# Gated attention and feed-forward block, then two sparse-attention and convolution layers

A Trainium2 kernel in Tile, and a series of changes to it. Each change is traced through the code, then its result is given.

The kernel runs one block of attention, gates and feed-forward, then a loop over `l` of two layers that join top-k attention with a 31-tap convolution. Weights stream through `load_w`, which splits them into high and low parts, and `gemm_tile` accumulates three products per k tile in a PSUM tile. In each layer the gates `sza` and `sz` are the halves of `gz`; `c` holds four convolution slices, the first `NDVE` computed by the vector engine from `u2` and the rest by `conv_pe` through the DRAM tile `ud`. Most large tiles are one-slot tags of the pool `sp`, so a tile takes over the bytes of the tag's earlier tile. Tile derives its waits for data from the order in which the code reads and writes each tile.

## The inputs

The reference program's inputs, by name, type and shape:

~~~text
x: float32 [1, 256, 1024]
meta_tokens: float32 [16, 1024]
w_in: float32 [1, 1024, 6720]
b_gate: float32 [1, 2048]
lb_logits: float32 [2, 1024]
hg_norm_g: float32 [1, 128]
w_hg_o: float32 [1, 1024, 1024]
q_a_norm_g: float32 [1, 256]
w_q_b: float32 [1, 256, 1536]
kv_a_norm_g: float32 [1, 256]
w_kv_b: float32 [1, 256, 2048]
w_mla_o: float32 [1, 1024, 1024]
w_out: float32 [1, 1024, 1024]
mix_pre_g: float32 [1, 1024]
mix_post_g: float32 [1, 1024]
ffn_pre_g: float32 [1, 1024]
ffn_post_g: float32 [1, 1024]
w_ffn_in: float32 [1, 1024, 5632]
w_ffn_out: float32 [1, 2816, 1024]
meta_tokens_2: float32 [16, 1024]
w_in_2: float32 [2, 1024, 4168]
conv_w_2: float32 [2, 31, 512]
conv_b_2: float32 [2, 512]
conv_ln_g_2: float32 [2, 512]
conv_ln_b_2: float32 [2, 512]
w_out_2: float32 [2, 1024, 1024]
post_ln_g_2: float32 [2, 1024]
post_ln_b_2: float32 [2, 1024]
~~~

## The kernel

This version passes the check below. Parts that the changes do not touch are left out, as marked.

~~~python
import math
from contextlib import ExitStack
import numpy as np
import concourse.bass as bass
import concourse.tile as tile
from concourse import mybir
from concourse._compat import with_exitstack
F32 = mybir.dt.float32
F32R = mybir.dt.float32r
BF16 = mybir.dt.bfloat16
I32 = mybir.dt.int32
AF = mybir.ActivationFunctionType
ALU = mybir.AluOpType
AX = mybir.AxisListType
PSUM = bass.MemoryType.PSUM
P = 128
D = 1024
KD = D // P
NM = 16
S = 256
L = NM + S
NH = 8
FH = 2816
KF = FH // P
DIN2 = 4168
CW = 31
PADW = CW - 1
UW = PADW + L + 2
NDVE = 2
ORDER = [4,6,0,2]
TOPK = min(256, L // 4)
EPS = 1e-6
LN_EPS = 1e-5
ALPHA = 4.0 ** 0.25
NEG = -1e30
MARK = -3.4e38
BIGV = 3.0e38
W1 = NM + P
XC = ((NM, P), (NM + P, P))
C_ID = 0
C_B1 = C_ID + 128
C_B2 = C_B1 + W1
C_COS = C_B2 + L
C_SIN = C_COS + L
C_HM = C_SIN + L
C_BM = C_HM + 8
C_DL = C_BM + 16
C_END = C_DL + 32
LEVELS = (0, 1, 2, 4, 8, 16)
PR = {}
_r = 0
for _n, _c in (("mix_pre", 8), ("lb", 16), ("b_gate", 16), ("hg_norm", 1), ("qa", 2), ("kva", 2), ("ffn_pre", 8),
               ("conv_b", 8), ("ln_g", 8), ("ln_b", 8), ("post_g", 16), ("post_b", 16)):
    PR[_n] = _r
    _r += _c
NPR = _r
PARAMS = (("mix_pre", "mix_pre_g"), ("lb", "lb_logits"), ("b_gate", "b_gate"), ("hg_norm", "hg_norm_g"),
          ("qa", "q_a_norm_g"), ("kva", "kv_a_norm_g"), ("ffn_pre", "ffn_pre_g"), ("conv_b", "conv_b_2"),
          ("ln_g", "conv_ln_g_2"), ("ln_b", "conv_ln_b_2"), ("post_g", "post_ln_g_2"), ("post_b", "post_ln_b_2"))
C_CW = NPR
C_WV = C_CW + 2 * 4 * CW
C_PRM = C_WV + 2 * P
def weight_plan():
    def by_cols(name, layer, starts, width=P):
        return [(name, layer, ((c, c + width),), 0, KD) for c in starts]
    def by_rows(name, layer, kt):
        return [(name, layer, ((hf * 512, hf * 512 + 512),), k, 2) for hf in range(2) for k in range(0, kt, 2)]
    p = by_cols("w_in", 0, list(range(0, 4608, P)) + list(range(4672, 6720, P))) + by_cols("w_in", 0, [4608], 64)
    p += [("w_kv_b", 0, ((512 * i, 512 * i + 512),), 0, 2) for i in range(4)]
# ... lines 70 to 74 left out
    for l in range(2):
        p += by_cols("w_in_2", l, range(0, 4096, P)) + by_cols("w_in_2", l, [4096], 72) + by_rows("w_out_2", l, KD)
    return p
def chunk_size(ch):
    return P * ch[4] * sum(b - a for a, b in ch[2])
def pack_weights(inputs):
    parts = []
    for name, layer, cols, k0, kn in weight_plan():
        w = inputs[name][layer][k0 * P:(k0 + kn) * P]
        w = np.concatenate([w[:, a:b] for a, b in cols], axis=1) if len(cols) > 1 else w[:, cols[0][0]:cols[0][1]]
        parts.append(w.reshape(kn, P, -1).transpose(1, 0, 2).reshape(-1))
    return np.concatenate(parts)
def pack_params(inputs):
    cols = [inputs[src].reshape(-1, P).T for _, src in PARAMS]
    cv = inputs["conv_w_2"]
    cols.append(cv.reshape(2, 4 * CW, P).transpose(2, 0, 1).reshape(P, -1))
    pad = np.concatenate([cv, np.zeros((2, 1, 512), cv.dtype)], axis=1)
    cols.append(pad.reshape(2, 8, 4, 4, 4, 32).transpose(2, 5, 0, 3, 4, 1).reshape(P, -1))
    return np.ascontiguousarray(np.concatenate(cols, axis=1))
def const_tables():
    c = np.zeros((P, C_END), np.float32)
    c[:, C_ID:C_ID + P] = np.eye(P, dtype=np.float32)
    q = np.arange(P)[:, None]
    c[:, C_B1:C_B1 + W1] = np.where(np.arange(W1)[None] <= q + NM, 0.0, NEG)
    c[:, C_B2:C_B2 + L] = np.where(np.arange(L)[None] <= q + W1, 0.0, NEG)
    inv = np.float32(1.0) / (np.float32(10000.0) ** (np.arange(0, 64, 2, dtype=np.float32) / np.float32(64)))
    ang = np.arange(L, dtype=np.float32)[None, :] * inv[:, None].astype(np.float32)
# ... lines 102 to 110 left out
    for i, h in enumerate(LEVELS):
        if h == 0:
            m[:, i] = s == t
        else:
            m[:, i] = (s // (2 * h) == t // (2 * h)) & (s % (2 * h) < h) & (t % (2 * h) >= h)
    return c, m
@with_exitstack
def tile_two_blocks(ctx, tc, a, out, dbg=None):
    nc = tc.nc
    V, A, G, T = nc.vector, nc.scalar, nc.gpsimd, nc.tensor
    cp = ctx.enter_context(tc.tile_pool(name="cp", bufs=1))
    sp = ctx.enter_context(tc.tile_pool(name="sp", bufs=1))
    wp = ctx.enter_context(tc.tile_pool(name="wp", bufs=3))
    tp = ctx.enter_context(tc.tile_pool(name="tp", bufs=2))
    sm = ctx.enter_context(tc.tile_pool(name="sm", bufs=2))
    dp = ctx.enter_context(tc.tile_pool(name="dp", bufs=2, space=bass.MemoryType.DRAM))
    pa = ctx.enter_context(tc.tile_pool(name="pa", bufs=4, space=PSUM))
    pm = ctx.enter_context(tc.tile_pool(name="pm", bufs=4, space=PSUM))
    def big(tag, shape, dt=F32, name=None):
        return sp.tile(shape, dt, tag=tag, name=name or tag)
    def tmp(shape, tag, dt=F32, bufs=None, name=None):
        return tp.tile(shape, dt, tag=tag, name=name or tag, bufs=bufs)
    def psa(name="acc"):
        return pa.tile([P, 512], F32, tag="acc", name=name)
    def psm(name="mis"):
        return pm.tile([P, 512], F32, tag="mis", name=name)
    def dump(name, ap):
        if dbg and name in dbg:
            nc.sync.dma_start(dbg[name], ap)
# ... lines 140 to 142 left out
    idt = cp.tile([P, P], F32, name="idt")
# ... lines 144 to 147 left out
    prm = cp.tile([P, C_PRM], F32, name="prm")
    nc.sync.dma_start(prm[:, :NPR], a["prm"][:, :NPR])
    def par(key, i=0, n=1):
        return prm[:, PR[key] + i:PR[key] + i + n]
    ident = idt
    ones = cp.tile([P, 1], F32, name="ones")
    V.memset(ones, 1.0)
    onesln = cp.tile([P, P], F32, name="onesln")
    V.memset(onesln, 1.0 / 512)
    wrm = cp.tile([P, 1], F32, name="wrm")
    A.activation(wrm, ones, AF.Tanh)
    mhalf = cp.tile([P, 8], F32, name="mhalf")
    G.memset(mhalf, -0.5)
    def rsqrt(x, n):
        y = sm.tile([P, 8], F32, tag="rsq", name="rsq", bufs=4)
        G.tensor_tensor(y[:, :n], x, mhalf[:, :n], op=ALU.pow)
        return y
    def spans(N):
        return [(o, min(P, N - o)) for o in range(0, N, P)]
    def col_sums(acc, N):
        ps = psm("cols")
        for c, (o, n) in enumerate(spans(N)):
            T.matmul(ps[:n, c:c + 1], lhsT=acc[:, o:o + n], rhs=ones[:, 0:1], start=True, stop=True)
        return ps
    def affine_cols(ps, N, mul, add):
        x = sm.tile([P, 4], F32, tag="rsx", name="rsx")
        nfull = N // P
        V.tensor_scalar(x[:, :nfull], ps[:, :nfull], mul, add, op0=ALU.mult, op1=ALU.add)
        nt = nfull
        if N % P:
            V.memset(x[:, nfull:nfull + 1], 1.0)
            V.tensor_scalar(x[:N % P, nfull:nfull + 1], ps[:N % P, nfull:nfull + 1], mul, add, op0=ALU.mult, op1=ALU.add)
            nt += 1
        return x[:, :nt], nt
    def bcast(r, N):
        pr = psm("rb")
        for c, (o, n) in enumerate(spans(N)):
            T.matmul(pr[:, o:o + n], lhsT=r[:n, c:c + 1].broadcast_to([n, P]), rhs=ident[:n, :n], start=True, stop=True)
        return pr
    def rstd_b(acc, N, dim, eps):
        x, nt = affine_cols(col_sums(acc, N), N, 1.0 / dim, eps)
        return bcast(rsqrt(x, nt), N)
    def sumsq_init(acc, src, N):
        A.activation(acc[:, :N], src, AF.Square)
    def sumsq_add(acc, src, N):
        sq = tmp([P, L], "sq")
        A.activation(sq[:, :N], src, AF.Square)
        V.tensor_tensor(acc[:, :N], acc[:, :N], sq[:, :N], op=ALU.add)
    def split(H, Lo, src, scale=None):
        if scale is None:
            A.activation(H, src, AF.Copy)
            V.tensor_tensor(Lo, src, H.bitcast(F32), op=ALU.subtract)
        else:
            A.activation(H, src, AF.Copy, scale=scale)
            V.scalar_tensor_tensor(Lo, src, scale, H.bitcast(F32), op0=ALU.mult, op1=ALU.subtract)
    offs, o = {}, 0
    for ch in weight_plan():
        offs[ch[0], ch[1], ch[2][0][0], ch[3]] = (o, ch)
        o += chunk_size(ch)
    def load_w(name, layer, c0, k0=0):
        o, ch = offs[name, layer, c0, k0]
        n, kt = chunk_size(ch) // P, ch[4]
        raw = wp.tile([P, 1024], F32, tag="wr", name="wr")
        H = wp.tile([P, 1024], F32R, tag="wh", name="wh")
        Lo = wp.tile([P, 1024], F32R, tag="wl", name="wl")
        nc.sync.dma_start(raw[:, :n], a["wpk"][o:o + P * n].rearrange("(p n) -> p n", p=P))
        A.activation(H[:, :n], raw[:, :n], AF.Copy)
        V.tensor_tensor(Lo[:, :n], raw[:, :n], H[:, :n].bitcast(F32), op=ALU.subtract)
        return (H[:, :n].rearrange("p (k m) -> p k m", k=kt), Lo[:, :n].rearrange("p (k m) -> p k m", k=kt))
    def mm3(ps, w, x, start, stop):
        (wH, wL), (xH, xL) = w, x
        T.matmul(ps, lhsT=wH, rhs=xH, start=start, stop=False)
        T.matmul(ps, lhsT=wH, rhs=xL, start=False, stop=False)
        T.matmul(ps, lhsT=wL, rhs=xH, start=False, stop=stop)
    def gemm_tile(w, c0, mc, xk, N):
        ps = psa()
        kt = len(xk)
        H, Lo = load_w(*w, c0)
        for k in range(kt):
            mm3(ps[:mc, :N], (H[:, k], Lo[:, k]), xk[k], k == 0, k == kt - 1)
        return ps[:mc, :N]
    def ktiles(H, Lo, kt, c0, c1):
        return [(H[:, k, c0:c1], Lo[:, k, c0:c1]) for k in range(kt)]
    def mean_sq(src, acc, dim):
        jk = big("s8", [P, D], name="jk")
        A.activation(jk[:src.shape[0], :src.shape[-1]], src, AF.Square, scale=dim ** -0.5, accum_out=acc)
    ms = sm.tile([P, 4], F32, name="ms1")
# ... lines 235 to 254 left out
    cst = cp.tile([P, C_END - C_COS], F32, name="cst")
# ... lines 256 to 263 left out
    lb = cp.tile([P, 6, 8], F32, name="lb")
# ... lines 265 to 276 left out
    hbg = cp.tile([P, 16], F32, name="hbg")
    V.tensor_scalar(hbg, par("b_gate", 0, 16), 0.5, None, op0=ALU.mult)
    gnh = cp.tile([P, 1], F32, name="gnh")
# ... lines 280 to 282 left out
    u_x = ktiles(uH, uL, KD, NM, L)
    def tanh_of(ps, N, bias=0.0):
        t = tmp([P, L], "th", bufs=2)
        A.activation(t[:, :N], ps, AF.Tanh, scale=0.5, bias=bias)
        return t[:, :N]
# ... lines 288 to 306 left out
    identb = cp.tile([P, P], BF16, name="identb")
    V.tensor_copy(identb, ident)
    cbias = cp.tile([P, W1 + L], BF16, name="cbias")
    V.tensor_copy(cbias, cb32)
    bias1, bias2 = cbias[:, :W1], cbias[:, W1:]
    m2T = cp.tile([P, KD, NM], F32, name="m2T")
# ... lines 313 to 339 left out
    def q_update(g, h, tot, off):
        gs = slice(4 * g, 4 * g + 4)
        nb = S // (2 * h)
        qv = Qd[:, gs].rearrange("p h (b two s) -> p h b two s", two=2, s=h)[:, :, :, 1]
        tv = tot[:, gs, off:off + 2 * nb].rearrange("p h (b two) -> p h b two", two=2)[:, :, :, 0]
        if h == 1:
            qv = qv[:, :, :, 0]
            V.tensor_tensor(qv, qv, tv, op=ALU.mult)
        else:
            V.tensor_tensor(qv, qv, tv.unsqueeze(3).broadcast_to([P, 4, nb, h]), op=ALU.mult)
# ... lines 350 to 399 left out
    dump("Amet", Amet)
    def to_tokens(srcT, Vt, g):
        for c, (o, n) in enumerate(XC):
            pt = psm("vtr")
            for j in range(4):
                T.transpose(pt[:, j * P:j * P + P], srcT[:, j, o:o + n], ident)
            A.copy(Vt[:, c, 4 * g:4 * g + 4], pt.rearrange("p (h t) -> p h t", h=4))
    def meta_part(vm, src, g):
        V.tensor_copy(vm[:, 4 * g:4 * g + 4], src[:, :, 0:NM])
    def meta_values(vm, name):
        pt = psm("vmt")
        T.transpose(pt[:, :P], vm, ident)
        Vz = big("vmz", [P, NH, P], name=name)
        V.tensor_tensor(Vz, pt[:, :P].unsqueeze(1).broadcast_to([P, NH, P]),
                        hm.unsqueeze(2).broadcast_to([P, NH, P]), op=ALU.mult)
        return Vz
# ... lines 416 to 426 left out
    for c in range(2):
        mso = sm.tile([P, 8], F32, tag="mso", name="mso")
# ... lines 429 to 447 left out
    dump("on", on)
    def swap_halves(dst, src):
        for b in range(4):
            s = b ^ 1
            nc.scalar.dma_start(dst[32 * b:32 * b + 32], src[32 * s:32 * s + 32])
    lat = big("s15", [P, 8, L], F32R, name="lat")
    def norm_small(c0, g_key, xk, N, i0):
        raw = tmp([P, 2, L], "x2", name="raw")
        acc = tmp([P, L], "nacc")
# ... lines 457 to 514 left out
    swap_halves(qs[:, :, :S], qr[:, :, :S])
    def rope(dst_lo, dst_hi, r, s, W, o):
        cb = cosT[:, o:o + W].unsqueeze(1).broadcast_to([P, 4, W])
        sb = sinT[:, o:o + W].unsqueeze(1).broadcast_to([P, 4, W])
        V.tensor_tensor(r, r, cb, op=ALU.mult)
        G.tensor_tensor(s, s, sb, op=ALU.mult)
        if dst_hi is None:
            V.tensor_tensor(dst_lo, r, s, op=ALU.add)
        else:
            V.tensor_tensor(r, r, s, op=ALU.add)
            A.copy(dst_lo, r[:64])
            A.copy(dst_hi, r[64:])
    rope(qzv[:64, :, 0], qzv[64:, :, 1], qr[:, :, :S], qs[:, :, :S], S, NM)
    def softmax(sc, hd, W, ps, bias):
        T.matmul(ps, lhsT=identb, rhs=bias, start=False, stop=True)
        row = sc[:, hd, :W]
        mx = sm.tile([P, 2], F32, tag="mx", name="mx", bufs=4)
        V.tensor_reduce(mx[:, 0:1], ps, axis=AX.X, op=ALU.max, negate=True)
        A.activation(row, ps, AF.Exp, bias=mx[:, 0:1], accum_out=mx[:, 1:2])
        V.reciprocal(mx[:, 1:2], mx[:, 1:2])
        A.activation(row, row, AF.Copy, scale=mx[:, 1:2])
    P1 = big("s6", [P, NH, W1], name="P1")
    P2 = big("s4", [P, NH, L], name="P2")
    for qt, (pt_, W, bias) in enumerate(((P1, W1, bias1), (P2, L, bias2))):
        for hd in range(NH):
            ps = psm("sc")
            T.matmul(ps[:, :W], lhsT=qn[:, hd, qt * P:qt * P + P], rhs=kn[:, hd, :W], start=True, stop=False)
            T.matmul(ps[:, :W], lhsT=qz[:, hd, qt * P:qt * P + P], rhs=kr[:, :W], start=False, stop=False)
            softmax(pt_, hd, W, ps[:, :W], bias)
    def transpose_p(P1, P2, PTm, mo, PT1, PT2):
        pt = psm("ptm")
        for i, src in enumerate((P1, P2)):
            pmt = tmp([P, NH, NM], "sq", name="pmt")
            A.copy(pmt, src[:, :, 0:NM])
            T.transpose(pt[:, i * P:i * P + P], pmt, ident)
        A.copy(PTm[:, mo:mo + S], pt[:, :S])
        for g in range(2):
            for src, o, dst in ((P1, NM, PT1[:, :, 0:P]), (P2, NM, PT1[:, :, P:S]), (P2, W1, PT2)):
                pt = psm("ptr")
                for j in range(4):
                    T.transpose(pt[:, j * P:j * P + P], src[:, 4 * g + j, o:o + P], ident)
                A.copy(dst[:, 4 * g:4 * g + 4], pt.rearrange("p (h t) -> p h t", h=4))
    PT1 = big("s5", [P, NH, S], name="PT1")
    PT2 = big("s9", [P, NH, P], name="PT2")
    PTm = big("amet", [P, S], name="PTm")
    transpose_p(P1, P2, PTm, 0, PT1, PT2)
    mlH = big("s7", [P, NH, S], F32R, name="mlH")
    mlL = big("s12", [P, NH, S], F32R, name="mlL")
    for hd in range(NH):
        ps = psm("pv")
        T.matmul(ps[:, :S], lhsT=Vl[:, 0, hd], rhs=PT1[:, hd], start=True, stop=False)
        T.matmul(ps[:, P:S], lhsT=Vl[:, 1, hd], rhs=PT2[:, hd], start=False, stop=False)
# ... lines 567 to 571 left out
    for h in range(NH):
        ps = gemm_tile(win, 3072 + h * P, P, u_x, S)
        t = tanh_of(ps, S)
        V.scalar_tensor_tensor(sg[:, h], t, 1.0, ps, op0=ALU.add, op1=ALU.mult)
    hgH = big("s8", [P, NH, S], F32R, name="hgH")
    hgL = big("s10", [P, NH, S], F32R, name="hgL")
    for hd in range(NH):
        pt = psm("otr")
        for c in range(2):
            T.transpose(pt[:, c * P:c * P + P], on[:, c, hd], ident)
        V.tensor_tensor(sg[:, hd], sg[:, hd], pt[:, :S], op=ALU.mult)
        split(hgH[:, hd], hgL[:, hd], sg[:, hd], gnh)
    mix = big("s15", [P, KD, S], name="mix")
    gates = {}
    for j in range(KD):
        ps = gemm_tile(win, 4672 + j * P, P, u_x, S)
        A.activation(mix[:, j], ps, AF.Tanh, scale=0.5, bias=hbg[:, j:j + 1])
    tb = big("s11", [P, KD, S], name="tb")
    for j in range(KD):
        ps = gemm_tile(win, 5696 + j * P, P, u_x, S)
        A.activation(tb[:, j], ps, AF.Tanh, scale=0.5, bias=hbg[:, 8 + j:9 + j])
    hg_k = ktiles(hgH, hgL, KD, 0, S)
    ml_k = ktiles(mlH, mlL, KD, 0, S)
    for j in range(KD):
        ps = gemm_tile(("w_hg_o", 0), j * P, P, hg_k, S)
        V.scalar_tensor_tensor(mix[:, j], mix[:, j], 1.0, ps, op0=ALU.add, op1=ALU.mult)
    mxH = big("s0", [P, KD, S], F32R, name="mxH")
    mxL = big("s1", [P, KD, S], F32R, name="mxL")
    for j in range(KD):
        ps = gemm_tile(("w_mla_o", 0), j * P, P, ml_k, S)
        V.scalar_tensor_tensor(tb[:, j], tb[:, j], 1.0, ps, op0=ALU.add, op1=ALU.mult)
        V.tensor_tensor(mix[:, j], mix[:, j], tb[:, j], op=ALU.add)
        split(mxH[:, j], mxL[:, j], mix[:, j], 0.5)
    dump("mix", mix)
    def gemm_tok(w, xk, hf, meta=None, order=None):
        pss = [psa() for _ in range(2)]
        pme = psm("meta") if meta is not None else None
        kt = len(xk)
        order = order or list(range(0, kt, 2))
        for k0 in order:
            H, Lo = load_w(*w, hf * 512, k0)
            for j in range(2):
# ... lines 614 to 620 left out
                if meta is not None:
                    T.matmul(pme[:48], lhsT=meta[:, k], rhs=H[:, j], start=st, stop=False)
                    T.matmul(pme[:48], lhsT=meta[:, k], rhs=Lo[:, j], start=False, stop=en)
        return pss if meta is None else (pss, pme)
    def row_bcast(rows):
        t = big("s13", [P, 2, D], name="gb")
        for i, row in enumerate(rows):
            nc.sync.dma_start(t[:, i], row.broadcast_to([P, D]))
        return t[:, 0], t[:, 1]
    def rms_residual(w, xk, gb, rpre=None):
        yg = big("s10", [P, 2, D], name="yg")
        mq = sm.tile([P, 2, 2], F32, tag="mq", name="mq")
# ... lines 633 to 638 left out
        m = sm.tile([P, 2], F32, tag="mq2", name="mq2")
# ... lines 640 to 643 left out
        else:
            rr = sm.tile([P, 2], F32, tag="rr", name="rr")
# ... lines 646 to 655 left out
    def feature_major(src, k):
        pt = psm("ftr")
        for c in range(2):
            T.transpose(pt[:, c * P:c * P + P], src[:, c, k * P:k * P + P], ident)
        return pt[:, :S]
    gb, gb_ffn = row_bcast((a["mix_post_g"], a["ffn_post_g"]))
    rms_residual(("w_out", 0), ktiles(mxH, mxL, KD, 0, S), gb)
    fiH = big("s0", [P, KD, S], F32R, name="fiH")
    fiL = big("s1", [P, KD, S], F32R, name="fiL")
    for j in range(KD):
        split(fiH[:, j], fiL[:, j], feature_major(xtok, j), par("ffn_pre", j))
    ms = sm.tile([P, 2], F32, name="ms2")
    for c in range(2):
        mean_sq(xtok[:, c], ms[:, c:c + 1], D)
    V.tensor_scalar(ms, ms, EPS, None, op0=ALU.add)
    r2c = cp.tile([P, 2], F32, name="r2c")
# ... lines 672 to 681 left out
    for j in range(KF):
        ps = gemm_tile(wfi, j * P, P, fi_k, S)
        gt = tmp([P, L], "rl", name="gt")[:, :S]
        V.tensor_tensor(gt, ps, r2b, op=ALU.mult)
        t = tanh_of(gt, S)
        V.scalar_tensor_tensor(gt, t, 1.0, gt, op0=ALU.add, op1=ALU.mult)
        ps = gemm_tile(wfi, FH + j * P, P, fi_k, S)
        V.tensor_tensor(gt, gt, ps, op=ALU.mult)
        split(aH[j // 8][:, j % 8], aL[j // 8][:, j % 8], gt, 0.5)
# ... lines 691 to 697 left out
    for l in range(2):
        last = l == 1
        q0 = NM if last else 0
        NQ = L - q0
        w = ("w_in_2", l)
        k_all = ktiles(hH, hL, KD, 0, L)
        k_x = ktiles(hH, hL, KD, NM, L)
        k_q = k_x if last else k_all
        c3 = big("s3", [P, NH * P + 1200], name="c3")
        c6 = big("s6", [P, NH * W1 + 1024], name="c6")
        def proj4(c0, kt, N, dst, scale=1.0):
            for j in range(4):
                ps = gemm_tile(w, c0 + j * P, P, kt, N)
                A.mul(dst[:, j, :N], ps, scale)
        def zero_pad(z):
            zv = z.rearrange("p (a two) t -> p a two t", two=2)
            G.memset(zv[64:, :, 0], 0.0)
            G.memset(zv[:64, :, 1], 0.0)
            return zv[:64, :, 0], zv[64:, :, 1]
        def silu2(c0, kt, N, dst):
            for j in range(4):
                ps = gemm_tile(w, c0 + j * P, P, kt, N)
                t = tanh_of(ps, N)
                V.scalar_tensor_tensor(dst[:, j, :N], t, 1.0, ps, op0=ALU.add, op1=ALU.mult)
        u4 = c3[:, NH * P:].rearrange("p (g t) -> p g t", g=4)
        w4 = c6[:, NH * W1:].rearrange("p (g b m) -> p g b m", g=4, b=8)
        UT = NQ + 28
        def conv_pe(j):
            G.tensor_tensor(w4.rearrange("p g b m -> p (g b) m"), wv[:, l, j].unsqueeze(2).broadcast_to([P, 32, 32]),
                            delta.unsqueeze(1).broadcast_to([P, 32, 32]), op=ALU.mult)
            for tau in range(4):
                nc.gpsimd.dma_start(u4[32 * tau:32 * tau + 32, :, :UT],
                                    ud[j - NDVE, :, q0 + tau:q0 + tau + UT].rearrange("(g c) t -> c g t", g=4))
            ps = psa("cvp")
            for b in range(8):
                for g in range(4):
                    T.matmul(ps[32 * g:32 * g + 32, :NQ], lhsT=w4[:, g, b], rhs=u4[:, g, 4 * b:4 * b + NQ],
                             start=b == 0, stop=b == 7)
            A.activation(c[:, j, :NQ], ps[:, :NQ], AF.Identity, bias=par("conv_b", 4 * l + j))
        yH = big("s12", [P, KD, L], F32R, name=f"yH{l}")
        yL = big("s15", [P, KD, L], F32R, name=f"yL{l}")
        gz = big("s11", [P, 2, 4, L], name="gz")
        sza, sz = gz[:, 0], gz[:, 1]
        u2 = big("s7", [P, 4, UW], name="u2")
        G.memset(u2[:, :, :PADW], 0.0)
        G.memset(u2[:, :, PADW + L:], 0.0)
        ud = dp.tile([4 - NDVE, P, UW], F32, name="ud")
        tg = big("kmz", [P, 4, L], name="tg")
        for j in range(4):
            ps = gemm_tile(w, 512 + j * P, P, k_all, L)
            A.activation(tg[:, j], ps, AF.Tanh, scale=0.5)
        for j in range(4):
            ps = gemm_tile(w, j * P, P, k_all, L)
            V.scalar_tensor_tensor(u2[:, j, PADW:PADW + L], tg[:, j], 1.0, ps, op0=ALU.add, op1=ALU.mult)
            if j >= NDVE:
                nc.gpsimd.dma_start(ud[j - NDVE], u2[:, j])
        c = big("kmz", [P, 4, L], name="cv")
        kw = tmp([P, L], "nacc", name="kw")
        ps = gemm_tile(w, 4096, 72, k_all, L)
        A.copy(kw[:72], ps)
        wiq = sm.tile([P, 2, 8], F32, tag="wiq", name="wiq")
        pt = psm("wit")
        for t, (o, n) in enumerate(XC):
            T.transpose(pt[:, t * 72:t * 72 + 72], kw[:72, o:o + n], ident[:72, :72])
        A.mul(wiq, pt[:, :144].rearrange("p (t c) -> p t c", t=2)[:, :, 64:72], 8.0 ** -0.5)
        kis = tmp([P, 2, L], "x2", name="kis")
        A.copy(kis[:64, 0], kw[:64])
        A.copy(kis[64:, 0], kw[:64])
        swap_halves(kis[:, 1], kis[:, 0])
        kir = big("kr", [P, L], name=f"kir{l}")
        V.tensor_tensor(kir, kis[:, 0], cosT, op=ALU.mult)
        V.tensor_tensor(kis[:, 1], kis[:, 1], sinT, op=ALU.mult)
        V.tensor_tensor(kir, kir, kis[:, 1], op=ALU.add)
        qiz = big("s5", [P, NH, S], name="qiz")
        zlo, zhi = zero_pad(qiz)
        qr = big("rp0", [P, 4, L], name="qir")
        qs = big("rp1", [P, 4, L], name="qis")
        proj4(3584, k_x, S, qr)
        swap_halves(qs[:, :, :S], qr[:, :, :S])
        rope(zlo, zhi, qr[:, :, :S], qs[:, :, :S], S, NM)
        vT = big("hv0", [P, 4, L], name="vT2")
        proj4(2560, k_all, L, vT)
        Vt = big("s13", [P, 2, 4, P], name="Vt2")
        to_tokens(vT, Vt, 0)
        Vm = big("vmz", [P, 4, P], name="Vm2")
        pt = psm("vmt")
        vm4 = tmp([P, P], "sq", name="vm4")
        V.tensor_copy(vm4.rearrange("p (a two s) -> p a two s", a=4, two=2)[:, :, 0], vT[:, :, 0:NM])
        V.tensor_copy(vm4.rearrange("p (a two s) -> p a two s", a=4, two=2)[:, :, 1], vT[:, :, 0:NM])
        T.transpose(pt[:, :P], vm4, ident)
        for a4 in range(4):
            V.tensor_tensor(Vm[:, a4].rearrange("p (two v) -> p two v", two=2), pt[:, :P].rearrange("p (two v) -> p two v", two=2),
                            hm[:, 2 * a4:2 * a4 + 2].unsqueeze(2).broadcast_to([P, 2, 64]), op=ALU.mult)
        qz = big("s4", [P, NH, L], name="qz2")
        zlo, zhi = zero_pad(qz[:, :, :NQ])
        qr = big("rp0", [P, 4, L], name="q2r")
        qs = big("rp1", [P, 4, L], name="q2s")
        proj4(1536, k_q, NQ, qr, 0.125)
        swap_halves(qs[:, :, :NQ], qr[:, :, :NQ])
        rope(zlo, zhi, qr[:, :, :NQ], qs[:, :, :NQ], NQ, q0)
        conv_pe(2)
        silu2(1024, k_q, NQ, sz)
        sel = tmp([P, 2, L], "x2", name="sel")
        selb = big("selb", [P, 2, L], BF16, name="selb")
        for t, (W, bias) in enumerate(((W1, bias1), (L, bias2))):
            sc = sel[:, t]
            for hd in range(NH):
                ps = psm("isc")
                T.matmul(ps[:, :W], lhsT=qiz[:, hd, t * P:t * P + P], rhs=kir[:, :W], start=True, stop=True)
                rl = tmp([P, L], "rl")
                A.activation(rl[:, :W], ps[:, :W], AF.Relu, scale=0.125)
                V.scalar_tensor_tensor(sc[:, :W], rl[:, :W], wiq[:, t, hd:hd + 1], bias if hd == 0 else sc[:, :W],
                                       op0=ALU.mult, op1=ALU.add)
            if t == 1:
                dump(f"isc{l}", sc)
            left = TOPK
            while left > 0:
                m8 = sm.tile([P, 8], F32, tag="m8", name="m8")
                V.max(m8, sc[:, :W])
                if left < 8:
                    V.memset(m8[:, left:], BIGV)
                V.match_replace(out=sc[:, :W], in_to_replace=m8, in_values=sc[:, :W], imm_value=MARK)
                left -= 8
            V.tensor_scalar(sc[:, :W], sc[:, :W], 2.0 * NEG, NEG, op0=ALU.is_gt, op1=ALU.mult)
            V.tensor_tensor(selb[:, t, :W], sc[:, :W], bias, op=ALU.add)
        kk = big("s9", [P, 4, L], name="kk")
        qr = big("rp0", [P, 4, L], name="k2r")
        qs = big("rp1", [P, 4, L], name="k2s")
        proj4(2048, k_all, L, qr)
        swap_halves(qs, qr)
        rope(kk, None, qr, qs, L, 0)
        conv_pe(3)
        PTm = big("amet", [P, L], name="PTm2")
        if not last:
            ps = psm("scm")
            for hd in range(NH):
                T.matmul(ps[:NM, hd * NM:hd * NM + NM], lhsT=qz[:, hd, 0:NM], rhs=kk[:, hd // 2, 0:NM], start=True, stop=True)
            Pm = tmp([NM, NH, NM], "sq", name="pm")
            V.tensor_tensor(Pm, ps[:NM, :P].rearrange("p (h s) -> p h s", h=NH),
                            biasm.unsqueeze(1).broadcast_to([NM, NH, NM]), op=ALU.add)
            mm_ = sm.tile([NM, 2, NH], F32, tag="mm_", name="mm_")
            V.tensor_reduce(mm_[:, 0], Pm, axis=AX.X, op=ALU.max)
            V.tensor_tensor(Pm, Pm, mm_[:, 0].unsqueeze(2).broadcast_to([NM, NH, NM]), op=ALU.subtract)
            A.activation(Pm, Pm, AF.Exp)
            V.tensor_reduce(mm_[:, 1], Pm, axis=AX.X, op=ALU.add)
            V.reciprocal(mm_[:, 1], mm_[:, 1])
            V.tensor_tensor(Pm, Pm, mm_[:, 1].unsqueeze(2).broadcast_to([NM, NH, NM]), op=ALU.mult)
            pt = psm("pmt")
            T.transpose(pt[:, :NM], Pm, ident[:NM, :NM])
            A.copy(PTm[:, :NM], pt[:, :NM])
        silu2(3072, k_q, NQ, sza)
        P1 = c6[:, :NH * W1].rearrange("p (h k) -> p h k", h=NH)
        P2 = big("s8", [P, NH, L], name="P22")
        for t, (pp, W) in enumerate(((P1, W1), (P2, L))):
            for hd in range(NH):
                ps = psm("sc")
                qo = (NM - q0) + t * P
                T.matmul(ps[:, :W], lhsT=qz[:, hd, qo:qo + P], rhs=kk[:, hd // 2, :W], start=True, stop=False)
                softmax(pp, hd, W, ps[:, :W], selb[:, t, :W])
        PT1 = big("s5", [P, NH, S], name="PT12")
        PT2 = c3[:, :NH * P].rearrange("p (h k) -> p h k", h=NH)
        transpose_p(P1, P2, PTm, NM, PT1, PT2)
        for a4 in range(4):
            ps = psm("pv")
            T.matmul(ps[:, q0:L], lhsT=Vm[:, a4], rhs=PTm[:, q0:L], start=True, stop=False)
            for j in range(2):
                hd = 2 * a4 + j
                T.matmul(ps[64 * j:64 * j + 64, W1:L], lhsT=Vt[:, 1, a4, 64 * j:64 * j + 64], rhs=PT2[:, hd], start=False, stop=False)
                T.matmul(ps[64 * j:64 * j + 64, NM:L], lhsT=Vt[:, 0, a4, 64 * j:64 * j + 64], rhs=PT1[:, hd], start=False, stop=True)
            V.tensor_tensor(sza[:, a4, :NQ], sza[:, a4, :NQ], ps[:, q0:L], op=ALU.mult)
            split(yH[:, 4 + a4, :NQ], yL[:, 4 + a4, :NQ], sza[:, a4, :NQ], 0.5)
        for j in range(NDVE):
            V.tensor_scalar(c[:, j, :NQ], u2[:, j, q0:q0 + NQ], cw[:, l, j:j + 1], par("conv_b", 4 * l + j), op0=ALU.mult, op1=ALU.add)
            for tap in range(1, CW):
                V.scalar_tensor_tensor(c[:, j, :NQ], u2[:, j, q0 + tap:q0 + tap + NQ], cw[:, l, 4 * tap + j:4 * tap + j + 1],
                                       c[:, j, :NQ], op0=ALU.mult, op1=ALU.add)
        dump(f"cv{l}", c)
        acc = tmp([P, L], "nacc")
        V.tensor_tensor(acc[:, :NQ], c[:, 0, :NQ], c[:, 1, :NQ], op=ALU.add)
        for j in (2, 3):
            V.tensor_tensor(acc[:, :NQ], acc[:, :NQ], c[:, j, :NQ], op=ALU.add)
        pmu = psm("mu")
        T.matmul(pmu[:, :NQ], lhsT=onesln, rhs=acc[:, :NQ], start=True, stop=True)
        acc = tmp([P, L], "nacc")
        for j in range(4):
            V.tensor_tensor(c[:, j, :NQ], c[:, j, :NQ], pmu[:, :NQ], op=ALU.subtract)
            (sumsq_init if j == 0 else sumsq_add)(acc, c[:, j, :NQ], NQ)
        rb = rstd_b(acc, NQ, 512, LN_EPS)
        for j in range(4):
            V.scalar_tensor_tensor(c[:, j, :NQ], c[:, j, :NQ], par("ln_g", 4 * l + j), rb[:, :NQ], op0=ALU.mult, op1=ALU.mult)
            A.activation(c[:, j, :NQ], c[:, j, :NQ], AF.Identity, bias=par("ln_b", 4 * l + j))
            t = tanh_of(c[:, j, :NQ], NQ)
            V.scalar_tensor_tensor(c[:, j, :NQ], t, 1.0, c[:, j, :NQ], op0=ALU.add, op1=ALU.mult)
            V.tensor_tensor(c[:, j, :NQ], c[:, j, :NQ], sz[:, j, :NQ], op=ALU.mult)
            split(yH[:, j, :NQ], yL[:, j, :NQ], c[:, j, :NQ], 0.25)
        dump(f"y{l}", yH.bitcast(F32))
        gb, bb = row_bcast((a["post_ln_g_2"][l:l + 1], a["post_ln_b_2"][l:l + 1]))
        xo = NM - q0
        y_k = ktiles(yH, yL, KD, xo, NQ)
        w2 = ("w_out_2", l)
        n = big("s10", [P, 2, D], name="n")
        bst = sm.tile([P, 3, 2, 6], F32, tag="bst", name="bst")
        mv = sm.tile([P, 3, 4], F32, tag="mv", name="mv")
        meta = None
        if not last:
            meta = big("s6", [P, KD, 48], F32R, name="ym")
            nm = big("s11", [NM, D], name="nm")
            mtok2 = big("s4", [NM, D], name="mtok2")
            nc.sync.dma_start(mtok2, a["meta_tokens_2"])
            A.copy(meta[:, :, 0:NM], yH[:, :, 0:NM].bitcast(F32))
            A.copy(meta[:, :, NM:32], yH[:, :, 0:NM].bitcast(F32))
            A.copy(meta[:, :, 32:48], yL[:, :, 0:NM].bitcast(F32))
        for hf in range(2):
            sl = slice(hf * 512, hf * 512 + 512)
            res = gemm_tok(w2, y_k, hf, meta, ORDER)
            pss = res if last else res[0]
            for c in range(2):
# ... lines 915 to 926 left out
        if not last:
# ... lines 928 to 934 left out
            for j in range(KD):
                pt = psm("ftr")
                T.transpose(pt[:, :NM], nm[:, j * P:j * P + P], ident[:NM, :NM])
                for c, (o, m) in enumerate(XC):
                    T.transpose(pt[:, o:o + m], n[:, c, j * P:j * P + P], ident)
                hf32 = tmp([P, L], "rl", name="hf32")
                V.tensor_scalar(hf32, pt[:, :L], par("post_g", 8 * l + j), par("post_b", 8 * l + j), op0=ALU.mult, op1=ALU.add)
                split(hH[:, j], hL[:, j], hf32)
            for c in range(2):
# ... lines 944 to 953 left out
_RAW = ['x', 'meta_tokens', 'meta_tokens_2', 'mix_post_g', 'ffn_post_g', 'post_ln_g_2', 'post_ln_b_2']
def given_arrays(inputs):
    inputs = {k: np.asarray(v) for k, v in inputs.items()}
    given = {name: np.ascontiguousarray(inputs[name]) for name in _RAW}
    given["wpk"] = pack_weights(inputs)
    given["prm"] = pack_params(inputs)
    given["cst"], given["msk"] = const_tables()
    return given
def kernel(**inputs):
    import concourse.bacc as _bacc
# ... lines 964 to 966 left out
    for name, arr in given_arrays(inputs).items():
        arrays[f"in_{name}_dram"] = arr
        args[name] = nc.dram_tensor(f"in_{name}_dram", arr.shape, mybir.dt.from_np(arr.dtype), kind="ExternalInput").ap()
    out = nc.dram_tensor("out_0_dram", (1, S, D), F32, kind="ExternalOutput").ap()
    with tile.TileContext(nc, schedule_with_timeline_sim=True) as tc:
        tile_two_blocks(tc, args, out)
    r = _run(nc, [arrays], core_ids=[0])
    return r.results[0]["out_0_dram"]
~~~

## The check

Each version is built for the chip and then run in the instruction-level simulator with its race detector on. The run must end, and the outputs must be finite and agree with the reference within bounds. A version can fail by a data race (a PSUM bank conflict among them), a semaphore race, a deadlock, NaN or inf, wrong values, a read of memory that it has not written, or a refusal by the build. The simulator fills memory that was never written with NaN and refuses most reads of bytes that still belong to an earlier tile. Tile gives a tile its slot at its first write; tiles of one tag take their slots in the order in which the code first writes them, while other ready work may be reordered; a deadlock over slots is found when the kernel is built.

## Change 1, to the kernel above

~~~diff
--- before.py
+++ after.py
@@ -27,7 +27,7 @@
 PADW = CW - 1
 UW = PADW + L + 2
 NDVE = 2
-ORDER = [4,6,0,2]
+ORDER = [0,2,4,6]
 TOPK = min(256, L // 4)
 EPS = 1e-6
 LN_EPS = 1e-5
@@ -845,7 +845,6 @@
             pt = psm("pmt")
             T.transpose(pt[:, :NM], Pm, ident[:NM, :NM])
             A.copy(PTm[:, :NM], pt[:, :NM])
-        silu2(3072, k_q, NQ, sza)
         P1 = c6[:, :NH * W1].rearrange("p (h k) -> p h k", h=NH)
         P2 = big("s8", [P, NH, L], name="P22")
         for t, (pp, W) in enumerate(((P1, W1), (P2, L))):
@@ -857,6 +856,7 @@
         PT1 = big("s5", [P, NH, S], name="PT12")
         PT2 = c3[:, :NH * P].rearrange("p (h k) -> p h k", h=NH)
         transpose_p(P1, P2, PTm, NM, PT1, PT2)
+        silu2(3072, k_q, NQ, sza)
         for a4 in range(4):
             ps = psm("pv")
             T.matmul(ps[:, q0:L], lhsT=Vm[:, a4], rhs=PTm[:, q0:L], start=True, stop=False)
~~~

The change sets `ORDER` to ascending k pairs for the `gemm_tok` call on `w_out_2` and moves `silu2(3072, k_q, NQ, sza)` from before the score loop to after `transpose_p`. Two things are to be checked: whether `sza` is fully written before the `a4` loop multiplies it by `ps`, and whether `gemm_tok` opens and closes each PSUM accumulation at the ends of the new `ORDER`.

`silu2(3072, k_q, NQ, sza)` makes four `gemm_tile` products, and `V.scalar_tensor_tensor(dst[:, j, :N], t, 1.0, ps, op0=ALU.add, op1=ALU.mult)` fills `sza[:, j, :NQ]` for j = 0 to 3. The lines it now passes, the score loop and `transpose_p`, touch `qz`, `kk`, `selb`, `P1`, `P2` and the transposed tiles, never `sza`. Its operand `k_q` views `hH` and `hL`, which are rewritten only in the layer's last part. The call stands directly above the `a4` loop, so all four slices are written in code order before `V.tensor_tensor(sza[:, a4, :NQ], sza[:, a4, :NQ], ps[:, q0:L], op=ALU.mult)` reads them, and Tile orders that read.

`y_k` has `KD` = 8 tiles, and `by_rows` packs `w_out_2` at k0 = 0, 2, 4 and 6. The new list names each start once, so every `load_w` key exists and each tile enters the sum once. It also equals `list(range(0, kt, 2))`, the sequence that `gemm_tok` itself builds when no order is given, so its ends are the ends of the function's default. The convolution's slices `yH[:, 0]` to `yH[:, 3]` are split above the call, so reading them first only moves a wait.

Verdict: it passes the check.

Result: the version passed the check.

## Change 2, on top of change 1

~~~diff
--- before.py
+++ after.py
@@ -26,8 +26,8 @@
 CW = 31
 PADW = CW - 1
 UW = PADW + L + 2
-NDVE = 2
-ORDER = [0,2,4,6]
+NDVE = 1
+ORDER = [4, 6, 0, 2]
 TOPK = min(256, L // 4)
 EPS = 1e-6
 LN_EPS = 1e-5
@@ -751,7 +751,6 @@
             V.scalar_tensor_tensor(u2[:, j, PADW:PADW + L], tg[:, j], 1.0, ps, op0=ALU.add, op1=ALU.mult)
             if j >= NDVE:
                 nc.gpsimd.dma_start(ud[j - NDVE], u2[:, j])
-        c = big("kmz", [P, 4, L], name="cv")
         kw = tmp([P, L], "nacc", name="kw")
         ps = gemm_tile(w, 4096, 72, k_all, L)
         A.copy(kw[:72], ps)
@@ -768,6 +767,15 @@
         V.tensor_tensor(kir, kis[:, 0], cosT, op=ALU.mult)
         V.tensor_tensor(kis[:, 1], kis[:, 1], sinT, op=ALU.mult)
         V.tensor_tensor(kir, kir, kis[:, 1], op=ALU.add)
+        def proj4(c0, kt, N, dst, scale=1.0):
+            for j in range(4):
+                ps = gemm_tile(w, c0 + j * P, P, kt, N)
+                A.mul(dst[:, j, :N], ps, scale)
+        def zero_pad(z):
+            zv = z.rearrange("p (a two) t -> p a two t", two=2)
+            G.memset(zv[64:, :, 0], 0.0)
+            G.memset(zv[:64, :, 1], 0.0)
+            return zv[:64, :, 0], zv[64:, :, 1]
         qiz = big("s5", [P, NH, S], name="qiz")
         zlo, zhi = zero_pad(qiz)
         qr = big("rp0", [P, 4, L], name="qir")
@@ -775,19 +783,6 @@
         proj4(3584, k_x, S, qr)
         swap_halves(qs[:, :, :S], qr[:, :, :S])
         rope(zlo, zhi, qr[:, :, :S], qs[:, :, :S], S, NM)
-        vT = big("hv0", [P, 4, L], name="vT2")
-        proj4(2560, k_all, L, vT)
-        Vt = big("s13", [P, 2, 4, P], name="Vt2")
-        to_tokens(vT, Vt, 0)
-        Vm = big("vmz", [P, 4, P], name="Vm2")
-        pt = psm("vmt")
-        vm4 = tmp([P, P], "sq", name="vm4")
-        V.tensor_copy(vm4.rearrange("p (a two s) -> p a two s", a=4, two=2)[:, :, 0], vT[:, :, 0:NM])
-        V.tensor_copy(vm4.rearrange("p (a two s) -> p a two s", a=4, two=2)[:, :, 1], vT[:, :, 0:NM])
-        T.transpose(pt[:, :P], vm4, ident)
-        for a4 in range(4):
-            V.tensor_tensor(Vm[:, a4].rearrange("p (two v) -> p two v", two=2), pt[:, :P].rearrange("p (two v) -> p two v", two=2),
-                            hm[:, 2 * a4:2 * a4 + 2].unsqueeze(2).broadcast_to([P, 2, 64]), op=ALU.mult)
         qz = big("s4", [P, NH, L], name="qz2")
         zlo, zhi = zero_pad(qz[:, :, :NQ])
         qr = big("rp0", [P, 4, L], name="q2r")
@@ -795,8 +790,12 @@
         proj4(1536, k_q, NQ, qr, 0.125)
         swap_halves(qs[:, :, :NQ], qr[:, :, :NQ])
         rope(zlo, zhi, qr[:, :, :NQ], qs[:, :, :NQ], NQ, q0)
-        conv_pe(2)
-        silu2(1024, k_q, NQ, sz)
+        kk = big("s9", [P, 4, L], name="kk")
+        qr = big("rp0", [P, 4, L], name="k2r")
+        qs = big("rp1", [P, 4, L], name="k2s")
+        proj4(2048, k_all, L, qr)
+        swap_halves(qs, qr)
+        rope(kk, None, qr, qs, L, 0)
         sel = tmp([P, 2, L], "x2", name="sel")
         selb = big("selb", [P, 2, L], BF16, name="selb")
         for t, (W, bias) in enumerate(((W1, bias1), (L, bias2))):
@@ -820,13 +819,45 @@
                 left -= 8
             V.tensor_scalar(sc[:, :W], sc[:, :W], 2.0 * NEG, NEG, op0=ALU.is_gt, op1=ALU.mult)
             V.tensor_tensor(selb[:, t, :W], sc[:, :W], bias, op=ALU.add)
-        kk = big("s9", [P, 4, L], name="kk")
-        qr = big("rp0", [P, 4, L], name="k2r")
-        qs = big("rp1", [P, 4, L], name="k2s")
-        proj4(2048, k_all, L, qr)
-        swap_halves(qs, qr)
-        rope(kk, None, qr, qs, L, 0)
-        conv_pe(3)
+        vT = big("hv0", [P, 4, L], name="vT2")
+        proj4(2560, k_all, L, vT)
+        Vt = big("s13", [P, 2, 4, P], name="Vt2")
+        to_tokens(vT, Vt, 0)
+        Vm = big("vmz", [P, 4, P], name="Vm2")
+        pt = psm("vmt")
+        vm4 = tmp([P, P], "sq", name="vm4")
+        V.tensor_copy(vm4.rearrange("p (a two s) -> p a two s", a=4, two=2)[:, :, 0], vT[:, :, 0:NM])
+        V.tensor_copy(vm4.rearrange("p (a two s) -> p a two s", a=4, two=2)[:, :, 1], vT[:, :, 0:NM])
+        T.transpose(pt[:, :P], vm4, ident)
+        for a4 in range(4):
+            V.tensor_tensor(Vm[:, a4].rearrange("p (two v) -> p two v", two=2), pt[:, :P].rearrange("p (two v) -> p two v", two=2),
+                            hm[:, 2 * a4:2 * a4 + 2].unsqueeze(2).broadcast_to([P, 2, 64]), op=ALU.mult)
+        def silu2(c0, kt, N, dst):
+            for j in range(4):
+                ps = gemm_tile(w, c0 + j * P, P, kt, N)
+                t = tanh_of(ps, N)
+                V.scalar_tensor_tensor(dst[:, j, :N], t, 1.0, ps, op0=ALU.add, op1=ALU.mult)
+        gz = big("s11", [P, 2, 4, L], name="gz")
+        sza, sz = gz[:, 0], gz[:, 1]
+        silu2(3072, k_q, NQ, sza)
+        c = big("kmz", [P, 4, L], name="cv")
+        u4 = c3[:, NH * P:].rearrange("p (g t) -> p g t", g=4)
+        w4 = c6[:, NH * W1:].rearrange("p (g b m) -> p g b m", g=4, b=8)
+        UT = NQ + 28
+        def conv_pe(j):
+            G.tensor_tensor(w4.rearrange("p g b m -> p (g b) m"), wv[:, l, j].unsqueeze(2).broadcast_to([P, 32, 32]),
+                            delta.unsqueeze(1).broadcast_to([P, 32, 32]), op=ALU.mult)
+            for tau in range(4):
+                nc.gpsimd.dma_start(u4[32 * tau:32 * tau + 32, :, :UT],
+                                    ud[j - NDVE, :, q0 + tau:q0 + tau + UT].rearrange("(g c) t -> c g t", g=4))
+            ps = psa("cvp")
+            for b in range(8):
+                for g in range(4):
+                    T.matmul(ps[32 * g:32 * g + 32, :NQ], lhsT=w4[:, g, b], rhs=u4[:, g, 4 * b:4 * b + NQ],
+                             start=b == 0, stop=b == 7)
+            A.activation(c[:, j, :NQ], ps[:, :NQ], AF.Identity, bias=par("conv_b", 4 * l + j))
+        for j in range(NDVE, 3):
+            conv_pe(j)
         PTm = big("amet", [P, L], name="PTm2")
         if not last:
             ps = psm("scm")
@@ -856,7 +887,8 @@
         PT1 = big("s5", [P, NH, S], name="PT12")
         PT2 = c3[:, :NH * P].rearrange("p (h k) -> p h k", h=NH)
         transpose_p(P1, P2, PTm, NM, PT1, PT2)
-        silu2(3072, k_q, NQ, sza)
+        yH = big("s12", [P, KD, L], F32R, name=f"yH{l}")
+        yL = big("s15", [P, KD, L], F32R, name=f"yL{l}")
         for a4 in range(4):
             ps = psm("pv")
             T.matmul(ps[:, q0:L], lhsT=Vm[:, a4], rhs=PTm[:, q0:L], start=True, stop=False)
@@ -866,6 +898,8 @@
                 T.matmul(ps[64 * j:64 * j + 64, NM:L], lhsT=Vt[:, 0, a4, 64 * j:64 * j + 64], rhs=PT1[:, hd], start=False, stop=True)
             V.tensor_tensor(sza[:, a4, :NQ], sza[:, a4, :NQ], ps[:, q0:L], op=ALU.mult)
             split(yH[:, 4 + a4, :NQ], yL[:, 4 + a4, :NQ], sza[:, a4, :NQ], 0.5)
+        silu2(1024, k_q, NQ, sz)
+        conv_pe(3)
         for j in range(NDVE):
             V.tensor_scalar(c[:, j, :NQ], u2[:, j, q0:q0 + NQ], cw[:, l, j:j + 1], par("conv_b", 4 * l + j), op0=ALU.mult, op1=ALU.add)
             for tap in range(1, CW):
~~~

The change sets `NDVE` to 1, restores `ORDER` to `[4, 6, 0, 2]`, and reorders the second block's projections, selection, value path, gates, convolution and tile declarations. Two things are to be checked: whether `conv_pe` and the vector loop together write every `c[:, j]` once from matching `ud` slices, and whether every tile moved, `gz`, `kk`, `yH` and `yL` included, takes its tag's slot after the earlier tile's last read.

With `NDVE` = 1, `ud` has three slices, and `nc.gpsimd.dma_start(ud[j - NDVE], u2[:, j])` stores j = 1, 2, 3 into slices 0, 1, 2. `conv_pe` loads with the same `ud[j - NDVE, ...]`. `range(NDVE, 3)` calls it for 1 and 2, the call `conv_pe(3)` below the `a4` loop for 3, and the vector loop covers j = 0. Each slice of `c` has one producer, and all stand above the first sum into `acc`.

`gz`, `yH` and `yL` are each declared twice, but every write follows the second declaration: both `silu2` calls and the in-place multiply of the `a4` loop for `gz`, the splits for `yH` and `yL`. A slot comes with the first write, so the unwritten tiles hold none.

On `s11`, `tb` was last read in the first block's mix loop. On `s9`, `kk` follows, in the printed lines, `PT2`, read by that block's value matmuls. `vT`, `Vt` and `Vm` move below the `kk` block and the selection, neither of which uses `hv0`, `s13` or `vmz`. `c` follows `tg` on `kmz`, last read while `u2` is built. `conv_pe(3)` uses `c6` above the line where `meta` takes `s6`. `sza` is filled before the `a4` loop and `sz` before its multiply in the normalisation loop.

Verdict: it passes the check.

Result: the version passed the check.

## Change 3, to the kernel above

~~~diff
--- before.py
+++ after.py
@@ -857,6 +857,8 @@
         PT1 = big("s5", [P, NH, S], name="PT12")
         PT2 = c3[:, :NH * P].rearrange("p (h k) -> p h k", h=NH)
         transpose_p(P1, P2, PTm, NM, PT1, PT2)
+        yH = big("s12", [P, KD, L], F32R, name=f"yH{l}")
+        yL = big("s15", [P, KD, L], F32R, name=f"yL{l}")
         for a4 in range(4):
             ps = psm("pv")
             T.matmul(ps[:, q0:L], lhsT=Vm[:, a4], rhs=PTm[:, q0:L], start=True, stop=False)
@@ -866,6 +868,8 @@
                 T.matmul(ps[64 * j:64 * j + 64, NM:L], lhsT=Vt[:, 0, a4, 64 * j:64 * j + 64], rhs=PT1[:, hd], start=False, stop=True)
             V.tensor_tensor(sza[:, a4, :NQ], sza[:, a4, :NQ], ps[:, q0:L], op=ALU.mult)
             split(yH[:, 4 + a4, :NQ], yL[:, 4 + a4, :NQ], sza[:, a4, :NQ], 0.5)
+        silu2(1024, k_q, NQ, sz)
+        conv_pe(3)
         for j in range(NDVE):
             V.tensor_scalar(c[:, j, :NQ], u2[:, j, q0:q0 + NQ], cw[:, l, j:j + 1], par("conv_b", 4 * l + j), op0=ALU.mult, op1=ALU.add)
             for tap in range(1, CW):
~~~

The change declares `yH` and `yL` again after `transpose_p` and adds a second `silu2(1024, k_q, NQ, sz)` and a second `conv_pe(3)` after the `a4` loop. Two things are to be checked: whether the first, unwritten `yH` and `yL` leave tags `s12` and `s15` free for the second pair, and whether the repeated calls rewrite `sz` and `c[:, 3]` with the same values before their readers.

Between the first `yH = big("s12", [P, KD, L], F32R, name=f"yH{l}")` and the second, no line writes either tile: the first writer is `split(yH[:, 4 + a4, :NQ], yL[:, 4 + a4, :NQ], sza[:, a4, :NQ], 0.5)`, below the second pair. Tile gives a slot at the first write, so the first pair occupies neither `s12` nor `s15`. The names then refer to the second pair in both groups of splits, in `y_k` and in the `meta` copies, so writers and readers agree on all eight k tiles.

The early `silu2(1024, k_q, NQ, sz)` and the late one multiply the same weight columns with the same `k_q`, views of `hH` and `hL` that stay unchanged until the layer's end. The only reader of `sz` is the multiply in the normalisation loop, below both.

`conv_pe(3)` rebuilds `w4` and reloads `u4` from `ud[1]`, which still holds `u2[:, 3]`. `w4` starts at column `NH * W1` of `c6` and `u4` at `NH * P` of `c3`, clear of `P1` and `PT2`. Its `start=b == 0` opens a fresh PSUM sum, so `c[:, 3]` gets the same value before `acc` reads it.

Verdict: it passes the check.

Result: the version passed the check.

## Change 4, on top of change 1

~~~diff
--- before.py
+++ after.py
@@ -26,7 +26,7 @@
 CW = 31
 PADW = CW - 1
 UW = PADW + L + 2
-NDVE = 2
+NDVE = 1
 ORDER = [0,2,4,6]
 TOPK = min(256, L // 4)
 EPS = 1e-6
@@ -719,6 +719,8 @@
                 ps = gemm_tile(w, c0 + j * P, P, kt, N)
                 t = tanh_of(ps, N)
                 V.scalar_tensor_tensor(dst[:, j, :N], t, 1.0, ps, op0=ALU.add, op1=ALU.mult)
+        gz = big("s11", [P, 2, 4, L], name="gz")
+        sza, sz = gz[:, 0], gz[:, 1]
         u4 = c3[:, NH * P:].rearrange("p (g t) -> p g t", g=4)
         w4 = c6[:, NH * W1:].rearrange("p (g b m) -> p g b m", g=4, b=8)
         UT = NQ + 28
@@ -736,8 +738,6 @@
             A.activation(c[:, j, :NQ], ps[:, :NQ], AF.Identity, bias=par("conv_b", 4 * l + j))
         yH = big("s12", [P, KD, L], F32R, name=f"yH{l}")
         yL = big("s15", [P, KD, L], F32R, name=f"yL{l}")
-        gz = big("s11", [P, 2, 4, L], name="gz")
-        sza, sz = gz[:, 0], gz[:, 1]
         u2 = big("s7", [P, 4, UW], name="u2")
         G.memset(u2[:, :, :PADW], 0.0)
         G.memset(u2[:, :, PADW + L:], 0.0)
@@ -788,6 +788,7 @@
         for a4 in range(4):
             V.tensor_tensor(Vm[:, a4].rearrange("p (two v) -> p two v", two=2), pt[:, :P].rearrange("p (two v) -> p two v", two=2),
                             hm[:, 2 * a4:2 * a4 + 2].unsqueeze(2).broadcast_to([P, 2, 64]), op=ALU.mult)
+        conv_pe(2)
         qz = big("s4", [P, NH, L], name="qz2")
         zlo, zhi = zero_pad(qz[:, :, :NQ])
         qr = big("rp0", [P, 4, L], name="q2r")
@@ -795,7 +796,7 @@
         proj4(1536, k_q, NQ, qr, 0.125)
         swap_halves(qs[:, :, :NQ], qr[:, :, :NQ])
         rope(zlo, zhi, qr[:, :, :NQ], qs[:, :, :NQ], NQ, q0)
-        conv_pe(2)
+        conv_pe(3)
         silu2(1024, k_q, NQ, sz)
         sel = tmp([P, 2, L], "x2", name="sel")
         selb = big("selb", [P, 2, L], BF16, name="selb")
@@ -826,7 +827,6 @@
         proj4(2048, k_all, L, qr)
         swap_halves(qs, qr)
         rope(kk, None, qr, qs, L, 0)
-        conv_pe(3)
         PTm = big("amet", [P, L], name="PTm2")
         if not last:
             ps = psm("scm")
@@ -856,7 +856,6 @@
         PT1 = big("s5", [P, NH, S], name="PT12")
         PT2 = c3[:, :NH * P].rearrange("p (h k) -> p h k", h=NH)
         transpose_p(P1, P2, PTm, NM, PT1, PT2)
-        silu2(3072, k_q, NQ, sza)
         for a4 in range(4):
             ps = psm("pv")
             T.matmul(ps[:, q0:L], lhsT=Vm[:, a4], rhs=PTm[:, q0:L], start=True, stop=False)
@@ -866,6 +865,7 @@
                 T.matmul(ps[64 * j:64 * j + 64, NM:L], lhsT=Vt[:, 0, a4, 64 * j:64 * j + 64], rhs=PT1[:, hd], start=False, stop=True)
             V.tensor_tensor(sza[:, a4, :NQ], sza[:, a4, :NQ], ps[:, q0:L], op=ALU.mult)
             split(yH[:, 4 + a4, :NQ], yL[:, 4 + a4, :NQ], sza[:, a4, :NQ], 0.5)
+        silu2(3072, k_q, NQ, sza)
         for j in range(NDVE):
             V.tensor_scalar(c[:, j, :NQ], u2[:, j, q0:q0 + NQ], cw[:, l, j:j + 1], par("conv_b", 4 * l + j), op0=ALU.mult, op1=ALU.add)
             for tap in range(1, CW):
~~~

The change sets `NDVE` to 1, moves `conv_pe(2)`, `conv_pe(3)` and the `gz` declaration earlier, and moves `silu2(3072, k_q, NQ, sza)` after the `a4` loop. Two things are to be checked: whether `sza` holds its gate values when the `a4` loop multiplies it by `ps`, and whether every `c[:, j]`, `c[:, 1]` included, is written by `conv_pe` or the vector loop before `acc` sums them.

`sza` is `gz[:, 0]`, and the only call that fills it, `silu2(3072, k_q, NQ, sza)`, now stands below the `a4` loop. The loop's `V.tensor_tensor(sza[:, a4, :NQ], sza[:, a4, :NQ], ps[:, q0:L], op=ALU.mult)` comes earlier in code order, so Tile keeps the fill behind it. The multiply has no gate values to read; this is one fault.

`NDVE` = 1 leaves `for j in range(NDVE):` only `c[:, 0]`. The calls left are `conv_pe(2)` and `conv_pe(3)`; none has j = 1. `ud[0]` receives `u2[:, 1]`, but no one loads it, so `c[:, 1]` has no writer. Yet `V.tensor_tensor(acc[:, :NQ], c[:, 0, :NQ], c[:, 1, :NQ], op=ALU.add)` reads it. `c` shares the single `kmz` slot with `tg`, so those bytes are still those of `tg[:, 1]`.

This read can be met first, since ready work may be reordered. It waits for the 31 taps over `u2[:, 0]`, ready work once `u2` exists, while the multiply needs projections, selection, scores and transposes before its `ps`. The read of `c[:, 1]` hits the earlier tile's bytes and is refused; a chip would add old tanh values.

Verdict: it reads memory that it has not written, or goes out of bounds.

Result: the version read memory that it had not written, or went out of bounds.

~~~text
RuntimeError: Attempt to read data for sbuf tensor cv_6088 (id: 712) accessed memory that's potentially conflicting with
  - tg_5828 (line 130, id: 687)
~~~

## Change 5, on top of change 1

~~~diff
--- before.py
+++ after.py
@@ -26,7 +26,7 @@
 CW = 31
 PADW = CW - 1
 UW = PADW + L + 2
-NDVE = 2
+NDVE = 1
 ORDER = [0,2,4,6]
 TOPK = min(256, L // 4)
 EPS = 1e-6
@@ -775,6 +775,7 @@
         proj4(3584, k_x, S, qr)
         swap_halves(qs[:, :, :S], qr[:, :, :S])
         rope(zlo, zhi, qr[:, :, :S], qs[:, :, :S], S, NM)
+        conv_pe(1)
         vT = big("hv0", [P, 4, L], name="vT2")
         proj4(2560, k_all, L, vT)
         Vt = big("s13", [P, 2, 4, P], name="Vt2")
@@ -788,6 +789,7 @@
         for a4 in range(4):
             V.tensor_tensor(Vm[:, a4].rearrange("p (two v) -> p two v", two=2), pt[:, :P].rearrange("p (two v) -> p two v", two=2),
                             hm[:, 2 * a4:2 * a4 + 2].unsqueeze(2).broadcast_to([P, 2, 64]), op=ALU.mult)
+        conv_pe(2)
         qz = big("s4", [P, NH, L], name="qz2")
         zlo, zhi = zero_pad(qz[:, :, :NQ])
         qr = big("rp0", [P, 4, L], name="q2r")
@@ -795,7 +797,7 @@
         proj4(1536, k_q, NQ, qr, 0.125)
         swap_halves(qs[:, :, :NQ], qr[:, :, :NQ])
         rope(zlo, zhi, qr[:, :, :NQ], qs[:, :, :NQ], NQ, q0)
-        conv_pe(2)
+        conv_pe(3)
         silu2(1024, k_q, NQ, sz)
         sel = tmp([P, 2, L], "x2", name="sel")
         selb = big("selb", [P, 2, L], BF16, name="selb")
@@ -826,7 +828,6 @@
         proj4(2048, k_all, L, qr)
         swap_halves(qs, qr)
         rope(kk, None, qr, qs, L, 0)
-        conv_pe(3)
         PTm = big("amet", [P, L], name="PTm2")
         if not last:
             ps = psm("scm")
@@ -856,7 +857,6 @@
         PT1 = big("s5", [P, NH, S], name="PT12")
         PT2 = c3[:, :NH * P].rearrange("p (h k) -> p h k", h=NH)
         transpose_p(P1, P2, PTm, NM, PT1, PT2)
-        silu2(3072, k_q, NQ, sza)
         for a4 in range(4):
             ps = psm("pv")
             T.matmul(ps[:, q0:L], lhsT=Vm[:, a4], rhs=PTm[:, q0:L], start=True, stop=False)
@@ -866,6 +866,7 @@
                 T.matmul(ps[64 * j:64 * j + 64, NM:L], lhsT=Vt[:, 0, a4, 64 * j:64 * j + 64], rhs=PT1[:, hd], start=False, stop=True)
             V.tensor_tensor(sza[:, a4, :NQ], sza[:, a4, :NQ], ps[:, q0:L], op=ALU.mult)
             split(yH[:, 4 + a4, :NQ], yL[:, 4 + a4, :NQ], sza[:, a4, :NQ], 0.5)
+        silu2(3072, k_q, NQ, sza)
         for j in range(NDVE):
             V.tensor_scalar(c[:, j, :NQ], u2[:, j, q0:q0 + NQ], cw[:, l, j:j + 1], par("conv_b", 4 * l + j), op0=ALU.mult, op1=ALU.add)
             for tap in range(1, CW):
~~~

The change sets `NDVE` to 1, adds `conv_pe(1)`, moves `conv_pe(2)` and `conv_pe(3)` earlier, and moves `silu2(3072, k_q, NQ, sza)` after the `a4` loop. Two things are to be checked: whether the three `conv_pe` calls read the right `ud` slices and reuse `u4` and `w4` only after the previous call's matmuls, and whether `sza` is written before the `a4` loop reads it.

With `NDVE` = 1, `ud` has three slices, filled from `u2[:, 1]`, `u2[:, 2]` and `u2[:, 3]`, and the three calls load `ud[0]`, `ud[1]` and `ud[2]`. Each call writes `w4` and `u4` and then reads them in 32 matmuls. Both are views of the tracked tiles `c6` and `c3`, so Tile holds the next call's writes behind those matmuls. With the vector loop's j = 0, all of `c` is written; this place holds.

`gz` takes the single slot of `s11` when `silu2(1024, k_q, NQ, sz)` first writes it, and that call fills only `gz[:, 1]`. `sza` is `gz[:, 0]`, the first 4 x 272 x 4 = 4352 bytes of each partition. In layer 0 those bytes were last written by `tb`, which spans 8 x 256 x 4 = 8192.

The only call that fills `sza` now stands below the `a4` loop, and Tile keeps it behind the loop's accesses in code order. At a4 = 0, `V.tensor_tensor(sza[:, a4, :NQ], sza[:, a4, :NQ], ps[:, q0:L], op=ALU.mult)` therefore reads bytes of `tb`, which the check refuses. A chip would scale the attention output by the old data of `tb`.

Verdict: it reads memory that it has not written, or goes out of bounds.

Result: the version read memory that it had not written, or went out of bounds.

~~~text
RuntimeError: Attempt to read data for sbuf tensor gz_5823 (id: 685) accessed memory that's potentially conflicting with
  - tb_2778 (line 130, id: 307)
~~~

## Change 6, on top of change 1

~~~diff
--- before.py
+++ after.py
@@ -795,8 +795,12 @@
         proj4(1536, k_q, NQ, qr, 0.125)
         swap_halves(qs[:, :, :NQ], qr[:, :, :NQ])
         rope(zlo, zhi, qr[:, :, :NQ], qs[:, :, :NQ], NQ, q0)
-        conv_pe(2)
-        silu2(1024, k_q, NQ, sz)
+        kk = big("s9", [P, 4, L], name="kk")
+        qr = big("rp0", [P, 4, L], name="k2r")
+        qs = big("rp1", [P, 4, L], name="k2s")
+        proj4(2048, k_all, L, qr)
+        swap_halves(qs, qr)
+        rope(kk, None, qr, qs, L, 0)
         sel = tmp([P, 2, L], "x2", name="sel")
         selb = big("selb", [P, 2, L], BF16, name="selb")
         for t, (W, bias) in enumerate(((W1, bias1), (L, bias2))):
@@ -856,7 +860,6 @@
         PT1 = big("s5", [P, NH, S], name="PT12")
         PT2 = c3[:, :NH * P].rearrange("p (h k) -> p h k", h=NH)
         transpose_p(P1, P2, PTm, NM, PT1, PT2)
-        silu2(3072, k_q, NQ, sza)
         for a4 in range(4):
             ps = psm("pv")
             T.matmul(ps[:, q0:L], lhsT=Vm[:, a4], rhs=PTm[:, q0:L], start=True, stop=False)
@@ -866,6 +869,7 @@
                 T.matmul(ps[64 * j:64 * j + 64, NM:L], lhsT=Vt[:, 0, a4, 64 * j:64 * j + 64], rhs=PT1[:, hd], start=False, stop=True)
             V.tensor_tensor(sza[:, a4, :NQ], sza[:, a4, :NQ], ps[:, q0:L], op=ALU.mult)
             split(yH[:, 4 + a4, :NQ], yL[:, 4 + a4, :NQ], sza[:, a4, :NQ], 0.5)
+        silu2(3072, k_q, NQ, sza)
         for j in range(NDVE):
             V.tensor_scalar(c[:, j, :NQ], u2[:, j, q0:q0 + NQ], cw[:, l, j:j + 1], par("conv_b", 4 * l + j), op0=ALU.mult, op1=ALU.add)
             for tap in range(1, CW):
~~~

The change replaces `conv_pe(2)` and `silu2(1024, k_q, NQ, sz)` with a `kk` projection block ahead of the selection, keeps the later `kk` block, and moves `silu2(3072, k_q, NQ, sza)` after the `a4` loop. Two things are to be checked: whether `sza` and `sz` are each written before their first read, and whether `c[:, 2]` is written before `acc` sums the four slices.

`silu2(1024, k_q, NQ, sz)` was the only call that filled `sz`, and the inserted `kk` block takes its place, so `sz` has no writer before the normalisation loop multiplies by it. `silu2(3072, k_q, NQ, sza)` stands below the `a4` loop, whose multiply reads `sza` first. Both halves of `gz` are thus read unwritten, two faults. The doubled `kk` block does no harm: the second `kk` takes `s9` after the first.

`conv_pe(2)` is gone too. `NDVE` = 2 gives the vector loop j = 0 and 1, and the remaining `conv_pe(3)` gives j = 3; nothing writes `c[:, 2]`. The loop `for j in (2, 3):` adds it to `acc`. `c` follows `tg` on the one `kmz` slot, so these bytes are still those of `tg[:, 2]`.

That addition can be met first, since ready work may be reordered. It waits for two runs of 31 taps over `u2` and one add, ready work once `u2` exists. The `a4` multiply needs selection, scores and `transpose_p` behind its `ps`, and the read of `sz` follows `acc` itself. The sum reads the earlier tile's bytes and is refused; a chip would add stale tanh values.

Verdict: it reads memory that it has not written, or goes out of bounds.

Result: the version read memory that it had not written, or went out of bounds.

~~~text
RuntimeError: Attempt to read data for sbuf tensor cv_6087 (id: 712) accessed memory that's potentially conflicting with
  - tg_5828 (line 130, id: 687)
~~~
